# A change to a kernel

A Trainium2 kernel in Tile. Each change is traced through the code before it is run; then its result is given, and at the end why.

## The inputs

From the reference program:

~~~python
D_MODEL = 1024
BATCH = 1
SEQ = 512
DEPTH = 1
DEC_BATCH = 1
DEC_SEQ = 2048
PAST_LEN = 128
HEAD_DIM = 64
DIFF_HEADS = D_MODEL // (4 * HEAD_DIM)
DIFF_VDIM = 2 * HEAD_DIM
DIFF_WIDTH = DIFF_HEADS * DIFF_VDIM
SWA_HEADS = D_MODEL // (2 * HEAD_DIM)
SWA_KV_HEADS = SWA_HEADS // 4
SWA_GROUP = SWA_HEADS // SWA_KV_HEADS
SWA_WIDTH = SWA_HEADS * HEAD_DIM
MIX_WIDTH = DIFF_WIDTH + SWA_WIDTH
WINDOW = 128
BLOCK = 128
QBLOCK = 128
N_EXPERTS = 16
EXPERT_FF = 1024
CAPACITY_FACTOR = 2
ROPE_THETA = 10000.0
EPS = 1e-6
W_DQ = DIFF_HEADS * 2 * HEAD_DIM
W_DK = DIFF_HEADS * 2 * HEAD_DIM
W_DV = DIFF_WIDTH
W_SQ = SWA_HEADS * HEAD_DIM
W_SK = SWA_KV_HEADS * HEAD_DIM
W_SV = SWA_KV_HEADS * HEAD_DIM
IN_WIDTH = W_DQ + W_DK + W_DV + W_SQ + W_SK + W_SV
kernel_name = "hymba_diff_band_gqa_expert_choice_encoder"
_drawn_inputs = setup_inputs
def setup_inputs(seed: int = 0) -> dict:
    key = jax.random.key(seed)
    ks = jax.random.split(key, 24)
    f32 = jnp.float32
    nrm = lambda k, shape, s: jax.random.normal(k, shape, f32) * s
    gain = lambda k, shape: 1.0 + 0.05 * jax.random.normal(k, shape, f32)
    return {
        "x_prompt": nrm(ks[0], (BATCH, SEQ, D_MODEL), 1.0),
        "x_sample": nrm(ks[1], (DEC_BATCH, DEC_SEQ, D_MODEL), 1.0),
        "attn_norm": gain(ks[2], (DEPTH, D_MODEL)),
        "w_in": nrm(ks[3], (DEPTH, D_MODEL, IN_WIDTH), D_MODEL ** -0.5),
        "diff_q_norm": gain(ks[4], (DEPTH, HEAD_DIM)),
        "diff_k_norm": gain(ks[5], (DEPTH, HEAD_DIM)),
        "lambda_q1": nrm(ks[6], (DEPTH, HEAD_DIM), 0.1),
        "lambda_k1": nrm(ks[7], (DEPTH, HEAD_DIM), 0.1),
        "lambda_q2": nrm(ks[8], (DEPTH, HEAD_DIM), 0.1),
        "lambda_k2": nrm(ks[9], (DEPTH, HEAD_DIM), 0.1),
        "diff_subln": gain(ks[10], (DEPTH, DIFF_VDIM)),
        "swa_q_norm": gain(ks[11], (DEPTH, HEAD_DIM)),
        "swa_k_norm": gain(ks[12], (DEPTH, HEAD_DIM)),
        "swa_sink": nrm(ks[13], (DEPTH, SWA_HEADS), 0.5),
        "w_out": nrm(ks[14], (DEPTH, MIX_WIDTH, D_MODEL), MIX_WIDTH ** -0.5),
        "ffn_norm": gain(ks[15], (DEPTH, D_MODEL)),
        "w_router": nrm(ks[16], (DEPTH, D_MODEL, N_EXPERTS), D_MODEL ** -0.5),
        "w_gate": nrm(ks[17], (DEPTH, N_EXPERTS, D_MODEL, EXPERT_FF), D_MODEL ** -0.5),
        "w_up": nrm(ks[18], (DEPTH, N_EXPERTS, D_MODEL, EXPERT_FF), D_MODEL ** -0.5),
        "w_down": nrm(ks[19], (DEPTH, N_EXPERTS, EXPERT_FF, D_MODEL), EXPERT_FF ** -0.5),
    }
def setup_inputs(seed=0):
    import zlib
    import numpy as np
    out = dict(_drawn_inputs(seed))
    spreads = {}
    factors = {'lambda_q1': 87.24,
     'lambda_k2': 100.924,
     'swa_q_norm': 6.672,
     'swa_k_norm': 8.0,
     'swa_sink': 8.0,
     'lambda_k1': 3.313}
    for name, (base, spread) in spreads.items():
        noise = np.random.default_rng([zlib.crc32(name.encode()), seed]).standard_normal(out[name].shape)
        drawn = base * np.exp(spread * noise) if base else spread * noise
        out[name] = __import__('jax').numpy.asarray(drawn.astype(out[name].dtype))
    for name, factor in factors.items():
        out[name] = (out[name] * factor).astype(out[name].dtype)
    return out
~~~

## The kernel

This version passes the check below. Parts that the changes do not touch are left out, as marked.

~~~python
import math
from contextlib import ExitStack
import concourse.bass as bass
import concourse.tile as tile
from concourse import mybir
from concourse.masks import make_identity
F32 = mybir.dt.float32
F32R = mybir.dt.float32r
BF = mybir.dt.bfloat16
I32 = mybir.dt.int32
AF = mybir.ActivationFunctionType
OP = mybir.AluOpType
AX = mybir.AxisListType.X
PSUM = bass.MemoryType.PSUM
DRAM = bass.MemoryType.DRAM
P = 128
D = 1024
KD = D // P
HD = 64
NS, NP = 16, 4
NB = NS + NP
T = NB * P
HEADS = 4
E = 16
CS, CP = 256, 64
# ... lines 26 to 31 left out
class Plan:
# ... lines 33 to 39 left out
    def op(s, turn, engine, length, f, *args, r=(), w=(), ring=None):
        i = len(s.ops)
        deps = {s.last[k] for k in [*r, *w] if k in s.last}
        for k in w:
            deps |= s.readers.pop(k, set())
            s.last[k] = i
        for name, n, key in s.listed(ring):
            keys = s.rings.setdefault(name, [])
            if keys:
                deps |= set(keys[-1][1][:1])
            if len(keys) >= n:
                deps |= set(keys[-n][1])
            keys.append((key, []))
        for k in r:
            s.readers.setdefault(k, set()).add(i)
        for keys in s.rings.values():
            for key, users in keys:
                if key in r or key in w:
                    users.append(i)
        s.ops.append((engine, length, f, args, deps - {i}, turn))
        return i
    def run(s):
        n = len(s.ops)
        after = [[] for _ in range(n)]
# ... lines 64 to 68 left out
        for i in range(n):
            if not left[i]:
                wait.setdefault(s.ops[i][0], []).append(i)
        order = []
        for _ in range(n):
# ... lines 74 to 84 left out
            for j in after[i]:
# ... lines 86 to 88 left out
                if not left[j]:
                    wait.setdefault(s.ops[j][0], []).append(j)
        for t, i in sorted(order):
            s.ops[i][2](*s.ops[i][3])
def hybrid_encoder_kernel(tc, a, out_s, out_p):
    nc = tc.nc
    ctx = ExitStack()
    def pool(stack, name, bufs=1, space=None, side=None):
        if space is DRAM:
            return stack.enter_context(tc.tile_pool(name=name, bufs=bufs, space=space))
        kw = {} if space is None else {"space": space}
        if side is not None:
            kw["side"] = side
        return stack.enter_context(tc.tile_pool(name=name, bufs=bufs, reuse_waits="tile", **kw))
    with ctx:
# ... lines 104 to 107 left out
        q_d = dram.tile([HEADS, 2, P, T], F32, name="q_d")
        k_d = dram.tile([HEADS, 2, P, T], F32, name="k_d")
        v_d = dram.tile([T, 512], F32, name="v_d")
        do_d = dram.tile([T, 512], F32, name="do_d")
        so_d = dram.tile([512, T], F32, name="so_d")
# ... lines 113 to 117 left out
        ident = cst.tile([P, P], F32, name="ident")
# ... lines 119 to 133 left out
        def split_w(hi, lo, raw, gain=None):
            if gain is None:
                nc.scalar.activation(hi, raw, AF.Copy)
                nc.vector.tensor_sub(lo, raw, hi.bitcast(F32))
            else:
                nc.scalar.activation(hi, raw, AF.Copy, scale=gain)
                nc.vector.scalar_tensor_tensor(lo, raw, gain, hi.bitcast(F32), op0=OP.mult, op1=OP.subtract)
        def mm3(out, xh, xl, wh, wl, start, stop):
            nc.tensor.matmul(out, xh, wh, start=start, stop=False)
            nc.tensor.matmul(out, xh, wl, start=False, stop=False)
            nc.tensor.matmul(out, xl, wh, start=False, stop=stop)
        def posblk(b):
            return b if b < NS else b - NS
        with ExitStack() as st:
# ... lines 148 to 164 left out
                return [(p or xsp).tile([P, KD, P], F32R, name=f"x{c}", bufs=1 if p else 2) for c in "hl"]
# ... lines 166 to 181 left out
                raw = wr.tile([P, 4, 512], F32, name="wraw")
# ... lines 183 to 190 left out
                    t = xtp.tile([P, NS, HD], F32, name="cs", tag="xtok")
# ... lines 192 to 244 left out
                hl = wk.tile([P, HEADS, 2, P], F32R, name="hl")
# ... lines 246 to 248 left out
            def store_pairs(dst, q, b):
                pk = ps1.tile([P, HEADS, P], F32, name="pk", tag="pk")
                hl = split_pairs(pk, q, HEADS)
                nc.sync.dma_start(dst[:, :, :, b * P:(b + 1) * P].rearrange("h s p t -> p (h s) t"),
                                  hl.rearrange("p h s t -> p (h s) t").bitcast(F32))
            def zt(tag="z"):
                return ps.tile([P, 512], F32, name=tag, tag=tag)
# ... lines 256 to 293 left out
            cs = load_cs()
            raws.append(load_w(a["w_in"][1], 1, True))
            xt = load_xtok(0)
# ... lines 297 to 314 left out
            xt = load_xtok(1)
# ... lines 316 to 320 left out
            for k in range(KD):
                for b in range(2):
                    mm_k(Z[b, 1], X[b], W[1], k)
                if k == 2:
                    store_pairs(q_d, R[0, 0][0], 0)
                    stats(1, xt)
                    xt = load_xtok(2)
                    norm_now(1, 0)
                    rope_now(2, 0)
                if k == 5:
                    store_pairs(q_d, R[1, 0][0], 1)
                    stats(2, xt)
                    xt = load_xtok(3)
# ... lines 334 to 349 left out
            xt = load_xtok(4)
# ... lines 351 to 375 left out
            RING = 4
            SQ, SV, SM, RK, RQ, M8, PS, PT, PO, BO = ({} for _ in range(10))
            for b in range(3, NB):
# ... lines 379 to 410 left out
                if b + 2 < NB:
                    xt = load_xtok(b + 2)
# ... lines 413 to 418 left out
                if b == NB - 2:
                    cs = load_cs()
# ... lines 421 to 431 left out
            def values(b, z):
# ... lines 433 to 449 left out
            def store_k(b):
                t1, f, G = RK[b]
                kd = smp.tile([P, 2, 2, HD], F32, name="kd", bufs=2)
# ... lines 453 to 455 left out
            def store_k2(b):
# ... lines 457 to 460 left out
                tok = slice(sl * P, (sl + 1) * P)
# ... lines 462 to 484 left out
            def window(b):
                first, last = (0, NS - 1) if b < NS else (NS, NB - 1)
                lo_b, hi_b = max(b - 1, first), min(b + 1, last)
                return lo_b, hi_b - lo_b + 1
            def band_s(b, h):
                lo_b, nk = window(b)
                keys = slice(lo_b % RING * P, (lo_b % RING + nk) * P)
# ... lines 492 to 538 left out
                    PT[b, c] = ptp.tile([P, 2, 3, 2, P], F32R, name="pt")
                nc.scalar.activation(PT[b, c][:, 0, :nk, i], PS[b, h][:, :nk], AF.Copy)
            def band_l(b, h):
                nk = window(b)[1]
                c, i = divmod(h, 2)
                pt = PT[b, c]
                nc.vector.tensor_sub(pt[:, 1, :nk, i], PS.pop((b, h))[:, :nk], pt[:, 0, :nk, i].bitcast(F32))
            def band_v(b, c):
                lo_b, nk = window(b)
                g = c // 2
                pt = PT.pop((b, c))
                if c % 2 == 0:
                    PO[b, g] = ps1.tile([P, 2, 2, P], F32, name="po", tag="po")
# ... lines 552 to 557 left out
            def band_o(b, g, i):
                po = PO[b, g].rearrange("p c i t -> p (c i) t")
# ... lines 560 to 588 left out
            events = []
            clock = [0]
            def at(dt, f, *args):
                events.append((clock[0] + dt, len(events), f, args))
            def tick(dt):
                clock[0] += dt
                while True:
                    due = [e for e in events if e[2] is not None and e[0] <= clock[0]]
                    if not due:
                        return
                    e = min(due, key=lambda e: e[:2])
                    events[e[1]] = (e[0], e[1], None, None)
                    e[2](*e[3])
# ... lines 602 to 619 left out
            def band_ops(b, h):
                c, g, odd = h // 2, h // 4, h % 2
                s, m, t, pt, po, o = (b, h, "s"), (b, h, "m"), (b, h, "t"), (b, c, "pt"), (b, g, "po"), (b, g, "o")
# ... lines 623 to 642 left out
            def band(b):
                for h in range(8):
                    for dt, _, _, _, _, _, f, *args in band_ops(b, h):
                        at(5 * h + dt, f, b, *args)
            def drain():
                left = {(f, args) for _, _, f, args in events if f is not None}
                ops = [(40 * b + 5 * h + op[0], b, h, op) for b in range(NB - 3, NB) for h in range(8) for op in band_ops(b, h)]
                pl = Plan()
                for i, (e, d) in enumerate((("pe", 0.45), ("act", 1.0), ("dve", 1.1))):
                    pl.op(0, e, d, store_qi, NB - 1, i, w=[("q", NB - 1)])
                for _, b, h, (_, e, d, r, w, ring, f, *args) in sorted(ops, key=lambda op: op[0]):
                    if b > NB - 3 or (f, (b, *args)) in left:
                        pl.op(8 * b + h, e, d, f, b, *args, r=[*r, (b, "m8")], w=w, ring=ring)
# ... lines 656 to 661 stand in the diff
                next_x(1, i)
            part_k(0)
            xr[2] = load_xr(2)
            for b in range(1, NB):
                if b + 2 < NB:
                    xr[b + 2] = load_xr(b + 2)
                if b + 1 < NB:
                    for i in range(4):
                        at(4 + 8 * i, next_x, b + 1, i)
                if b >= 2:
                    band(b - 2)
                part_k(b)
                part_q(b)
# ... lines 675 to 690 stand in the diff
                        nc.sync.dma_start(t[r * HD:(r + 1) * HD, c].bitcast(F32), src[:, c])
            def load_keys(h):
                k = (kp1 if h % 2 else kp0).tile([P, 2, 2, NS * P], F32R, name="kd")
                load_k(k, k_d[h, :, :, :NS * P].rearrange("s (c d) t -> d c s t", d=HD))
                keys[h] = k
            def load_values(h):
                v = vp.tile([P, NS, P], F32, name="vd")
                nc.sync.dma_start(v, v_d[:NS * P, h * P:(h + 1) * P].rearrange("(b p) d -> p b d", p=P))
                values[h] = v
            def load_queries(h, i):
                q = queries[h, i] = qp.tile([P, 2, 4 * P], F32R, name="qd")
# ... lines 702 to 715 stand in the diff
                def __init__(u, n, h, i):
                    u.n, u.h, u.i, u.nb = n, h, i, NP if u.small else NS
                    u.S = {}
                def keys(u, c, hl, k0):
                    return keys[u.h][:, c, hl, k0:k0 + 512]
# ... lines 721 to 727 stand in the diff
                    c, half = divmod(j, 2)
                    s = u.S[j] = pss.tile([P, 1024], F32, name="s")
                    for jj in range(2):
                        u.qk(s[:, jj * 512:(jj + 1) * 512], c, half * 1024 + jj * 512)
                def m(u, j):
                    if j == 0:
                        u.mx = wk.tile([P, 2, 3], F32, name="cmx")
                    m = u.mx[:, j // 2]
                    nc.vector.tensor_reduce(m[:, j % 2:j % 2 + 1], u.S[j], axis=AX, op=OP.max)
                    if j % 2:
                        nc.vector.tensor_scalar(m[:, 2:], m[:, 0:1], m[:, 1:2], -SCALE, op0=OP.max, op1=OP.mult)
                def exp(u, j):
                    c, half = divmod(j, 2)
                    if j == 0:
# ... lines 742 to 748 stand in the diff
                    u.r = wk.tile([P, 2], F32, name="cr")
                    nc.vector.tensor_add(u.r, u.sm[:, :, 0], u.sm[:, :, 1])
                    u.ratio()
                def ratio(u):
# ... lines 753 to 755 left out
                def combine_v(u):
                    p0, p1 = (u.pr[c][:, :VW] for c in range(2))
                    nc.vector.scalar_tensor_tensor(p0, p1, u.r[:, 1:2], p0, op0=OP.mult, op1=OP.add)
                def combine_p(u, i):
                    p0, p1 = (u.pr[c] if u.small else u.pr[c][:, VW:] for c in range(2))
                    if i == 0:
                        nc.gpsimd.tensor_scalar(p1, p1, u.r[:, 1:2], 1.0, op0=OP.mult, op1=OP.mult)
                    else:
                        nc.gpsimd.tensor_tensor(p0, p0, p1, op=OP.add)
                def t(u, g):
                    u.pt = ps1.tile([P, 4, P], F32, name="cpt")
                    for j in range(4):
                        kb = 4 * g + j
# ... lines 769 to 779 stand in the diff
                def fin(u, i):
                    if i == 0:
                        u.o = wk.tile([P, P], F32, name="co")
                        nc.vector.tensor_scalar(u.o, u.po, u.rs[:, 0:1], None, op0=OP.mult)
                    elif i == 1:
                        u.ss = wk.tile([P, 3], F32, name="css")
                        nc.scalar.activation(wk.tile([P, P], F32, name="csq", bufs=2), u.o, AF.Square,
                                             accum_out=u.ss[:, 0:1])
                    elif i == 2:
# ... lines 789 to 793 left out
                def store(u, late):
                    b = u.i + (NS if u.small else 0)
                    (nc.gpsimd if late else nc.sync).dma_start(do_d[b * P:(b + 1) * P, u.h * P:(u.h + 1) * P], u.o)
                def plan(u, pl):
                    k, q = ("k", u.h), ("q", u.h, u.i // 4)
                    op = lambda kind, *a, **kw: pl.op(u.n + TURN[kind], *a, **kw)
                    s, m, p, r = ([(u, x, j) for j in range(4)] for x in "smpr")
                    for c in range(2):
                        for j in range(2 * c, 2 * c + 2):
                            op(f"q{j}", "pe", 0.87, u.q, j, r=[k, q], w=[s[j]], ring=("s", 3, s[j]))
# ... lines 804 to 810 stand in the diff
                    op("c", "pool", 2.9, u.combine_p, 1, r=[p[2], p[3]], w=[p[1]])
                    u.plan_out(op, ("v", u.h), p)
                def plan_out(u, op, v, p):
                    t, a, o, f = (u, "t"), (u, "a"), (u, "o"), (u, "f")
                    for g in range(u.nb // 4):
                        op(f"t{g}", "pe", 0.44, u.t, g, r=p[:1] if g == 0 else p[:2], w=[t], ring=("t", 1, t))
                        op(f"a{g}", "act", 0.5, u.tc, g, r=[t], w=[(a, g)], ring=None if g else ("a", 2, (a, g)))
                        op(f"o{g}", "pe", 0.87, u.pv, g, r=[(a, g), (a, 0), v], w=[o], ring=None if g else ("o", 1, o))
# ... lines 819 to 829 stand in the diff
                    u.mx = wk.tile([P, 2], F32, name="pmx")
# ... lines 831 to 891 stand in the diff
        slots = keep.tile([P, NS, E], F32, name="slots")
# ... lines 893 to 909 stand in the diff
            cmp = wk.tile([P, size], F32, name="cmp" + nm, tag="cmp" + nm, bufs=1).bitcast(BF)
            cmp = cmp[:, :nj * nb * E].rearrange("p (j b e) -> p j b e", j=nj, b=nb)
            t = wk.tile([P, nj, E], F32, name="t" + nm, bufs=1)
            r = wk.tile([P, E], I32, name="r" + nm, bufs=1)
            base = wk.tile([P, nj, E], I32, name="base" + nm, bufs=1)
            nc.vector.memset(th, 0)
            cf = cand.bitcast(F32)
            def over(x):
                return x[:, None, :].to_broadcast([P, nj, E])
            for i in range(30 // bits):
# ... lines 920 to 925 left out
                nc.vector.tensor_tensor(cmp, aff[:, None].to_broadcast([P, nj, nb, E]),
                                        cf[:, :, None, :].to_broadcast([P, nj, nb, E]), op=OP.is_ge)
                if i:
                    nc.vector.tensor_tensor(th, th, r, op=OP.bitwise_or)
                if bit:
# ... lines 931 to 938 stand in the diff
                with nc.allow_low_precision(reason="sums of at most seven equal powers of two are exact"):
                    nc.vector.tensor_reduce(r, t.rearrange("p j e -> p e j"), axis=AX, op=OP.add)
            nc.vector.tensor_tensor(th, th, r, op=OP.bitwise_or)
            thb = th.bitcast(F32)[:, None, :].to_broadcast([P, nb, E])
            m = wk.tile([P, 2, nb, E], BF, name="gteq" + nm, bufs=1)
            nc.vector.tensor_tensor(m[:, 0], aff, thb, op=OP.is_gt)
            nc.vector.tensor_tensor(m[:, 1], aff, thb, op=OP.is_equal)
            yield
            n = 2 * nb * E
# ... lines 948 to 954 stand in the diff
            nc.scalar.activation(run[0], sums(ones), AF.Copy)
            st, cur = 1, 0
            while st < nb:
                x, y = run[cur], run[1 - cur]
                eng.tensor_tensor(y[:, :, st:], x[:, :, st:], x[:, :, :nb - st], op=OP.add)
                eng.tensor_copy(y[:, :, :st], x[:, :, :st])
                st, cur = 2 * st, 1 - cur
            if nb == NS:
                for _ in range(3):
# ... lines 964 to 988 left out
        def w_load():
            i = state["load"]
            if i < len(chunks):
                raw = wrw.tile([P, 2048], F32, name="wraw")
                nc.sync.dma_start(raw, chunks[i])
                state["raw"][i] = raw
                state["load"] += 1
        def w_split():
            i = state["split"]
            if i < len(chunks):
                hi = wsp.tile([P, 2048], F32R, name="whi")
                lo = wsp.tile([P, 2048], F32R, name="wlo")
# ... lines 1001 to 1034 stand in the diff
            def slow(b):
# ... lines 1036 to 1042 stand in the diff
                lo = wk.tile([P, KD, P], F32R, name="ntl", bufs=1)
                split_w(hi, lo, pt)
# ... lines 1045 to 1059 stand in the diff
                out, n2d, r, aff = where(b)
                h = H[b]
                nc.sync.dma_start(out[r * P:(r + 1) * P, :], h)
                s = wk.tile([P, 3], F32, name="dst")
                n2 = wk.tile([P, D], F32, name="n2", bufs=1)
                nc.scalar.activation(n2, h, AF.Square, accum_out=s[:, 0:1])
                nc.vector.tensor_scalar(s[:, 1:2], s[:, 0:1], 1.0 / D, EPS, op0=OP.mult, op1=OP.add)
                pow_mhalf(s[:, 2:3], s[:, 1:2], 1)
                if slow(b):
                    nc.scalar.activation(n2, h, AF.Copy, scale=s[:, 2:3])
# ... lines 1070 to 1072 left out
                if b == NB - 1:
                    slot()
                nc.sync.dma_start(n2d[r * P:(r + 1) * P, :], n2)
# ... lines 1076 to 1082 stand in the diff
                                         start=(j == 0 and k == 0), stop=(j == 1 and k == KD - 1))
                lt = wk.tile([2 * E, P], F32, name="lt", bufs=1)
                nc.scalar.activation(lt, pr[:2 * E, :P], AF.Copy)
                RT[b] = pr, lt
            def router_2(b):
                out, n2d, r, aff = where(b)
                pr, lt = RT.pop(b)
                nc.tensor.transpose(pr[:, P:P + 2 * E], lt, ident[:2 * E, :2 * E])
                lg = wk.tile([P, E], F32, name="lg")
                sm = wk.tile([P, 4], F32, name="dsm")
                nc.vector.tensor_copy(lg, pr[:, P + E:P + 2 * E])
                nc.vector.tensor_add(lg, lg, pr[:, P:P + E])
                nc.vector.tensor_reduce(sm[:, 0:1], lg, axis=AX, op=OP.max)
                nc.vector.tensor_scalar(sm[:, 1:2], sm[:, 0:1], -1.0, None, op0=OP.mult)
# ... lines 1097 to 1124 stand in the diff
                if gens:
                    try:
# ... lines 1127 to 1158 stand in the diff
                    w_load()
                    w_load()
                if b == NB - 1:
                    w_split()
                    w_split()
                    w_load()
# ... lines 1165 to 1170 stand in the diff
            ps = pool(st, "psE", 2, PSUM)
            NT = NTOK
            groups = [(0, P), (P, P), (2 * P, CP)]
            class Exp:
                pass
            def onehot_s(x, b0=0, b1=NS):
                if b0 == 0:
                    x.oh = wk.tile([P, NS, CS], BF, name="oh", bufs=1)
                for b in range(b0, b1):
                    nc.vector.tensor_scalar(x.oh[:, b, :], iota_s, slots[:, b, x.e:x.e + 1], None, op0=OP.is_equal)
            def onehot_p(x):
                x.ohp = wk.tile([P, NP, 2 * CP], BF, name="ohp", bufs=1)
                for b in range(NP):
                    nc.vector.tensor_scalar(x.ohp[:, b, :], iota_p, slotp[:, b, x.e:x.e + 1], None, op0=OP.is_equal)
            def pick(x, g0, g1):
                e = x.e
                if g0 == 0:
# ... lines 1188 to 1194 stand in the diff
                    for b in range(nb):
                        lhs = x.oh[:, b, gi * P:(gi + 1) * P] if gi < 2 else x.ohp[:, b, :]
                        rhs = (auxs if gi < 2 else auxp)[:, b, e, :]
                        nc.tensor.matmul(pav[:, gi, :5], lhs, rhs, start=(b == 0), stop=(b == nb - 1))
                gs = slice(g0, g1)
# ... lines 1200 to 1212 left out
            def first_turn(x, q):
                if q < 4:
                    pt = ps.tile([P, 2, 2 * P], F32, name="pt0", tag=f"gu{q % 2}")
                    ks, ts = slice(2 * q, 2 * q + 2), slice(0, 2 * P)
                else:
                    pt = ps.tile([P, KD, CP], F32, name="pt0", tag="dn")
# ... lines 1219 to 1226 left out
            def turn(x, k):
                if k == 0:
                    new_x(x)
                pt = ps.tile([P, 512], F32, name="pt", bufs=1)
# ... lines 1231 to 1234 left out
            def gate_up(x, f, mid):
                wh, wl = state["w"].pop(x.e * 12 + f)
                wh = wh.rearrange("p (s k f) -> p s k f", s=2, f=P)
                wl = wl.rearrange("p (s k f) -> p s k f", s=2, f=P)
# ... lines 1239 to 1256 left out
            def down(x, half):
# ... lines 1258 to 1260 left out
                for gi in range(3):
                    p = ps.tile([P, 512], F32, name="dn")
                    for f in range(KD):
                        wh, wl = ws[f // 4]
# ... lines 1265 to 1309 left out
            for e in range(E):
# ... lines 1311 to 1313 left out
                x.hl = xp.tile([P, KD, 2 * P], F32R, name="hl", bufs=1)
# ... lines 1315 to 1332 left out
def _layout(inputs):
# ... lines 1334 to 1352 left out
    cs = np.stack([np.cos(ang), np.sin(ang) * sgn]).astype(np.float32)
# ... lines 1354 to 1370 left out
~~~

## The check

Each version is built for the chip and then run in the instruction-level simulator with its race detector on. The run must end, and the outputs must be finite and agree with the reference within bounds. A version can fail by a data race, a semaphore race, a deadlock, NaN or inf, wrong values, a read of memory that it has not written, or a refusal by the build. The simulator fills memory that was never written with NaN and refuses most reads of bytes that still belong to an earlier tile. Tile gives a tile its slot at its first write; tiles of one tag take their slots in the order in which the code first writes them, while other ready work may be reordered; a deadlock over slots is found when the kernel is built.

## Change 1, to the kernel above

~~~diff
--- before.py
+++ after.py
@@ -656,6 +656,7 @@
                     else:
                         pl.place(ring)
                 pl.run()
+                events.clear()
             part_q(0)
             store_pairs(k_d, R[NB - 1, 1][0], NB - 1)
             for i in range(4):
@@ -675,16 +676,18 @@
                 part_v(b)
             drain()
         wrw = pool(ctx, "wrE", 2, side="right")
+        stay = ExitStack()
+        kp1 = pool(stay, "kC1")
+        kp0 = pool(stay, "kC0")
+        mxp = pool(stay, "mxD", 2)
         with ExitStack() as st:
-            pp = pool(st, "pC", 3)
-            kp1 = pool(st, "kC1")
-            kp0 = pool(st, "kC0")
-            qp = pool(st, "qC", 4)
+            qp = pool(st, "qC", 2)
+            pp = pool(st, "pC", 2)
             vp = pool(st, "vC", 2)
             wk = pool(st, "wkC", 6)
             pss = pool(st, "psC", 3, PSUM)
             ps1 = pool(st, "psC1", 1, PSUM)
-            keys, values, queries = {}, {}, {}
+            keys, values, queries, prompts = {}, {}, {}, {}
             def load_k(t, src):
                 for r in range(2):
                     for c in range(2):
@@ -702,14 +705,16 @@
                 for s in range(2):
                     nc.sync.dma_start(q[s * HD:(s + 1) * HD].bitcast(F32),
                                       q_d[h, s, :, 4 * i * P:4 * (i + 1) * P].rearrange("(c d) t -> d c t", d=HD))
-            def load_prompt_keys():
-                k = kp1.tile([P, 2, 2 * HEADS, NP * P], F32R, name="kd")
-                load_k(k, k_d[:, :, :, NS * P:].rearrange("h s (c d) t -> d c (h s) t", d=HD))
-                keys["p"] = k
-            def load_prompt_values():
-                v = vp.tile([P, NP, HEADS * P], F32, name="vd")
-                nc.sync.dma_start(v, v_d[NS * P:, :].rearrange("(b p) d -> p b d", p=P))
-                values["p"] = v
+            def load_prompt(h):
+                t = pp.tile([P, 6, NP * P], F32R, name="ph")
+                k = t[:, :4].rearrange("p (c s) n -> p c s n", c=2)
+                load_k(k, k_d[h, :, :, NS * P:].rearrange("s (c d) t -> d c s t", d=HD))
+                for s in range(2):
+                    nc.sync.dma_start(t[s * HD:(s + 1) * HD, 4:].bitcast(F32),
+                                      q_d[h, s, :, NS * P:].rearrange("(c d) t -> d c t", d=HD))
+                v = pp.tile([P, NP, P], F32, name="pv")
+                nc.sync.dma_start(v, v_d[NS * P:, h * P:(h + 1) * P].rearrange("(b p) d -> p b d", p=P))
+                prompts[h] = k, t[:, 4:], v
             VW = 768
             class Unit:
                 small = False
@@ -721,7 +726,8 @@
                 def values(u, kb):
                     return values[u.h][:, kb, :]
                 def qk(u, s, c, k0):
-                    q = queries[u.h, (NS if u.small else u.i) // 4][:, c, u.i % 4 * P:(u.i % 4 + 1) * P]
+                    q = prompts[u.h][1] if u.small else queries[u.h, u.i // 4]
+                    q = q[:, c, u.i % 4 * P:(u.i % 4 + 1) * P]
                     for hl in range(2):
                         nc.tensor.matmul(s, q, u.keys(c, hl, k0), start=(hl == 0), stop=(hl == 1))
                 def q(u, j):
@@ -742,7 +748,7 @@
                         u.pr = {}
                         u.sm = wk.tile([P, 2, 2], F32, name="csum")
                     if half == 0:
-                        u.pr[c] = pp.tile([P, NS * P], F32, name=f"p{c}")
+                        u.pr[c] = pp.tile([P, NS * P], F32, name=f"p{c}", bufs=3 - c)
                     nc.scalar.activation(u.pr[c][:, half * 1024:(half + 1) * 1024], u.S.pop(j), AF.Exp,
                                          bias=u.mx[:, c, 2:], scale=SCALE, accum_out=u.sm[:, c, half:half + 1])
                 def sums(u):
@@ -769,11 +775,11 @@
                         nc.tensor.transpose(u.pt[:, j, :], u.pr[0][:, kb * P:(kb + 1) * P], ident)
                 def tc(u, g):
                     if g == 0:
-                        u.aT = pp.tile([P, NS, P], F32, name="aT", bufs=2)
+                        u.aT = pp.tile([P, u.nb, P], F32, name="aT", bufs=2)
                     nc.scalar.activation(u.aT[:, 4 * g:4 * g + 4, :], u.pt, AF.Copy)
                 def pv(u, g):
                     if g == 0:
-                        u.po = ps1.tile([P, P], F32, name="cpo")
+                        u.po = ps1.tile([P, 512], F32, name="cpo")[:, :P]
                     for j in range(4):
                         kb = 4 * g + j
                         nc.tensor.matmul(u.po, u.aT[:, kb, :], u.values(kb), start=(kb == 0), stop=(kb == u.nb - 1))
@@ -804,7 +810,7 @@
                             op(f"m{j}", "dve", 1.15 + 0.25 * (j % 2), u.m, j, r=[s[j]] + m[:j], w=[m[j]])
                         for j in range(2 * c, 2 * c + 2):
                             op(f"e{j}", "act", 1.1, u.exp, j, r=[s[j], m[2 * c], m[2 * c + 1]] + p[:j], w=[p[j]],
-                               ring=None if j % 2 else (f"p{c}", 3, p[j]))
+                               ring=None if j % 2 else (f"p{c}", 3 - c, p[j]))
                     op("r", "dve", 0.5, u.sums, r=p, w=[r[0]])
                     op("v", "dve", 0.95, u.combine_v, r=[r[0], p[2], p[3]], w=[p[0]])
                     op("c", "pool", 1.8, u.combine_p, 0, r=[r[0]], w=[p[2], p[3]])
@@ -819,11 +825,11 @@
                     for i, (e, d) in enumerate((("dve", 0.27), ("act", 0.3), ("dve", 0.13), ("pool", 0.5), ("dve", 0.27))):
                         op("f", e, d, u.fin, i, r=[o] if i == 0 else [], w=[f])
                     late = u.h == HEADS - 1 and u.i >= u.nb - 4
-                    op("f", "pool" if late else "sp", 1.1 if late else 0.1, u.store, late, r=[f])
+                    op("f", "pool" if late else "sp", 1.1 if late else 0.1, u.store, late, r=[f], w=[("st", u.n)])
             class Prompt(Unit):
                 small = True
                 def q(u):
-                    u.S = pss.tile([P, 2, 512], F32, name="s", tag="s")
+                    u.S = pss.tile([P, 2, 512], F32, name="s", bufs=1)
                     for c in range(2):
                         u.qk(u.S[:, c], c, 0)
                 def m(u):
@@ -831,61 +837,118 @@
                     nc.vector.tensor_reduce(u.mx, u.S, axis=AX, op=OP.max)
                     nc.vector.tensor_scalar(u.mx, u.mx, -SCALE, None, op0=OP.mult)
                 def keys(u, c, hl, k0):
-                    return keys["p"][:, c, 2 * u.h + hl]
+                    return prompts[u.h][0][:, c, hl]
                 def values(u, kb):
-                    return values["p"][:, kb, u.h * P:(u.h + 1) * P]
+                    return prompts[u.h][2][:, kb, :]
                 def exp(u):
-                    u.pr = [pp.tile([P, NS * P], F32, name=f"p{c}")[:, :NP * P] for c in range(2)]
+                    u.pr = [pp.tile([P, NP * P], F32, name=f"p{c}") for c in range(2)]
                     u.r = wk.tile([P, 2], F32, name="cr")
                     for c in range(2):
                         nc.scalar.activation(u.pr[c], u.S[:, c], AF.Exp, bias=u.mx[:, c:c + 1], scale=SCALE,
                                              accum_out=u.r[:, c:c + 1])
-                def plan(u, pl):
-                    s, m, p = (u, "s"), (u, "m"), (u, "p")
-                    op = lambda kind, *a, **kw: pl.op(u.n, *a, **kw)
-                    op("q", "pe", 0.87, u.q, r=["kp", ("q", u.h, NS // 4)], w=[s], ring=("s", 3, s))
-                    op("m", "dve", 1.3, u.m, r=[s], w=[m])
-                    op("e", "act", 1.2, u.exp, r=[s, m], w=[p], ring=[("p0", 3, p), ("p1", 3, p)])
-                    op("r", "dve", 0.35, u.ratio, w=[p])
-                    op("c", "pool", 0.75, u.combine_p, 0, w=[p])
-                    op("c", "pool", 1.2, u.combine_p, 1, w=[p])
-                    u.plan_out(op, "vp", [p])
+                def start(u):
+                    u.q()
+                    u.m()
+                    at(2, u.exp)
+                    at(3, u.ratio)
+                    for i in range(2):
+                        at(3, u.combine_p, i)
+                    at(11, u.t, 0)
+                    at(11, u.tc, 0)
+                    at(12, u.pv, 0)
+                    for i, dt in enumerate((12, 12, 14, 14, 16)):
+                        at(dt, u.fin, i)
+                    at(16, u.store, False)
+            def load_wo(c, h):
+                raw = wo_raw[c, h] = wrw.tile([P, 2048], F32, name="wraw")
+                nc.sync.dma_start(raw.rearrange("p (k n) -> p k n", k=4),
+                                  a["w_out"].rearrange("(k p) n -> p k n", p=P)[:, 4 * h:4 * h + 4, c * 512:(c + 1) * 512])
+            def new_wo(c):
+                wo[c] = (kp0, kp1)[c].tile([P, 2, KD, 512], F32R, name="wo", tag="kd")
+            def split_wo_h(c, h, k):
+                if h == k == 0:
+                    new_wo(c)
+                nc.scalar.activation(wo[c][:, 0, 4 * h + k], wo_raw[c, h][:, k * 512:(k + 1) * 512], AF.Copy)
+            def split_wo_l(c, h, k, eng):
+                eng.tensor_tensor(wo[c][:, 1, 4 * h + k], wo_raw[c, h][:, k * 512:(k + 1) * 512],
+                                  wo[c][:, 0, 4 * h + k].bitcast(F32), op=OP.subtract)
+            def load_mx(b):
+                tok = slice(b * P, (b + 1) * P)
+                mix = mxp.tile([P, 512], F32, name="mix")
+                nc.sync.dma_start(mix, do_d[tok, :])
+                mixT = mxp.tile([P, 4, P], F32, name="mixT")
+                nc.sync.dma_start(mixT, so_d[:, tok].rearrange("(k p) t -> p k t", p=P))
+                return mix, mixT
+            def load_res(b):
+                xt = mxp.tile([P, D], F32, name="xres")
+                nc.sync.dma_start(xt, a["x"][b * P:(b + 1) * P, :])
+                H[b] = xt
+            def mt_tiles():
+                return [mxp.tile([P, KD, P], F32R, name=f"mt{c}") for c in "hl"]
+            def first_mx():
+                MX[0], MX[1] = load_mx(0), load_mx(1)
+                load_res(0)
+            def first_t():
+                MT[0] = mt_tiles()
+                first["t"] = ps1.tile([P, 4, P], F32, name="cpt")
+                for k in range(4):
+                    nc.tensor.transpose(first["t"][:, k, :], MX[0][0][:, k * P:(k + 1) * P], ident)
+            def first_split(i):
+                src = first["t"] if i < 2 else MX[0][1]
+                hi, lo = (t[:, i // 2 * 4:i // 2 * 4 + 4] for t in MT[0])
+                if i % 2 == 0:
+                    nc.scalar.activation(hi, src, AF.Copy)
+                else:
+                    (nc.vector if i == 1 else nc.gpsimd).tensor_tensor(lo, src, hi.bitcast(F32), op=OP.subtract)
+            def first_out(k):
+                if k == 0:
+                    first["o"] = pss.tile([P, 1024], F32, name="s")[:, :512]
+                mm3(first["o"], MT[0][0][:, k, :], MT[0][1][:, k, :], wo[0][:, 0, k], wo[0][:, 1, k], k == 0, k == KD - 1)
+            def first_add():
+                nc.vector.tensor_add(H[0][:, :512], first["o"], H[0][:, :512])
+            H, N2, NT_, MT, MX, RT, first = ({} for _ in range(7))
+            wo, wo_raw = {}, {}
             TURN = dict(a0=-0.01, a1=-0.49, a2=0.61, a3=0.45, c=-1.42, e0=2.6, e1=2.66, e2=-0.18, e3=-0.49, f=-0.45, m0=0.03, m1=-3.4, m2=3.71, m3=1.29, o0=3.18, o1=1.34, o2=7.13, o3=1.53, q0=0.59, q1=1.65, q2=1.38, q3=-2.66, r=-0.28, t0=2.07, t1=-1.63, t2=1.25, t3=0.21, v=0.48)
             pl = Plan()
             def plan_queries(h, i):
-                pl.op(-1, "load", 2, load_queries, h, i, w=[("q", h, i)], ring=("qd", 4, ("q", h, i)))
+                pl.op(-1, "load", 2, load_queries, h, i, w=[("q", h, i)], ring=("qd", 2, ("q", h, i)))
             def plan_keys(h):
                 pl.op(-1, "load", 20, load_keys, h, w=[("k", h)], ring=(f"kd{h % 2}", 1, ("k", h)))
             def plan_values(h):
                 pl.op(-1, "load", 5, load_values, h, w=[("v", h)], ring=("vd", 2, ("v", h)))
-            pl.op(-1, "load", 8, load_prompt_keys, w=["kp"], ring=("kd1", 1, "kp"))
-            plan_queries(0, NS // 4)
-            plan_queries(1, NS // 4)
-            pl.op(-1, "load", 4, load_prompt_values, w=["vp"], ring=("vd", 2, "vp"))
-            plan_queries(2, NS // 4)
-            plan_queries(3, NS // 4)
+            stream = [(h, i) for h in range(HEADS) for i in range(NS // 4)]
+            plan_queries(*stream.pop(0))
             plan_keys(0)
-            stream = [(h, i) for h in range(HEADS) for i in range(NS // 4)]
-            n = 0
-            for h in range(HEADS):
-                for i in range(NP):
-                    Prompt(n, h, i).plan(pl)
-                    n += 1
-                if stream and h:
-                    plan_queries(*stream.pop(0))
             plan_values(0)
+            plan_queries(*stream.pop(0))
             plan_keys(1)
-            plan_queries(*stream.pop(0))
+            late = NS * (HEADS - 1)
             for h in range(HEADS):
                 for i in range(NS):
-                    Unit(n, h, i).plan(pl)
-                    n += 1
+                    if h * NS + i == late + NS - 1:
+                        pl.op(-1, "load", 2, first_mx, w=["mx"], r=[("st", late + i) for i in range(4)])
+                        pl.op(late + NS - 2, "pe", 0.44, first_t, r=["mx"], w=["mt"], ring=("t", 1, "mt"))
+                        for i, (e, d) in enumerate((("act", 0.5), ("dve", 0.6), ("act", 0.6), ("pool", 1.25))):
+                            pl.op(late + NS - 2, e, d, first_split, i, r=["mx", "mt"] + [("ms", i - 1)] * (i % 2), w=[("ms", i)])
+                    Unit(h * NS + i, h, i).plan(pl)
                     if i % 4 == 3 and stream:
                         plan_queries(*stream.pop(0))
                     if i == 3 and h + 1 < HEADS:
                         if h:
                             plan_keys(h + 1)
                         plan_values(h + 1)
+            for c in range(2):
+                for h in range(2):
+                    raw = ("wr", c, h)
+                    pl.op(-1, "load", 3, load_wo, c, h, w=[raw], ring=("wr", 2, raw))
+                    for k in range(0 if c else 4):
+                        hi, n = ("wh", h, k), late + 4 + 4 * h + k
+                        pl.op(n, "act", 0.6, split_wo_h, c, h, k, r=[raw, ("wh", 0, 0)], w=[hi], ring=None if h + k else ("kd0", 1, hi))
+                        pl.op(n, "pool", 1.25, split_wo_l, c, h, k, nc.gpsimd, r=[raw, hi], w=[("wl", h, k)])
+            for k in range(KD):
+                pl.op(late + NS + 8, "pe", 0.64, first_out, k, r=[("wl", 1, 3), ("ms", 3 if k > 3 else 1)], w=["out"],
+                      ring=None if k else ("s", 3, "out"))
+            pl.op(late + NS + 8, "dve", 0.6, first_add, r=["out", "mx"])
             pl.run()
         affs = keep.tile([P, NS, E], F32, name="affs")
         affp = keep.tile([P, NP, E], F32, name="affp")
@@ -893,17 +956,12 @@
         slotp = keep.tile([P, NP, E], F32, name="slotp")
         auxs = keep.tile([P, NS, E, 5], BF, name="auxs")
         auxp = keep.tile([P, NP, E, 5], BF, name="auxp")
-        wsp = pool(ctx, "wsE", 3)
-        tk = pool(ctx, "topk")
-        pst = pool(ctx, "psT", 1, PSUM)
+        tk = pool(ctx, "topk", side="right")
         bits = 3
         nj = (1 << bits) - 1
         steps = tk.tile([P, 30 // bits, nj], I32, name="steps")
-        for i in range(30 // bits):
-            for j in range(nj):
-                nc.gpsimd.memset(steps[:, i, j:j + 1], (j + 1) << (30 - bits * (i + 1)))
         def choose(aff, slot, nb, C, nm):
-            wk, ps = tk, pst
+            wk = tk
             th = wk.tile([P, E], I32, name="th" + nm, bufs=1)
             cand = wk.tile([P, nj, E], I32, name="cand" + nm, bufs=1)
             size = max(2 * nj, 16) * nb * E // 4
@@ -931,8 +989,7 @@
                     nc.vector.tensor_tensor(base, over(th), steps[:, i + 1, :, None].to_broadcast([P, nj, E]),
                                             op=OP.bitwise_or)
                 yield
-                cnt = ps.tile([P, 512], F32, name="cnt")
-                cv = cnt[:, :nj * E].rearrange("p (j e) -> p j e", e=E)
+                cv = small_ps()[:, :nj * E].rearrange("p (j e) -> p j e", e=E)
                 for b in range(nb):
                     nc.tensor.matmul(cv, ones, cmp[:, :, b, :], start=(b == 0), stop=(b == nb - 1))
                 nc.vector.tensor_scalar(t, cv, float(C), float(1 << bit), op0=OP.is_ge, op1=OP.mult)
@@ -948,7 +1005,7 @@
             run = wk.tile([P, size], F32, name="run" + nm, tag="cmp" + nm, bufs=1)
             run = [run[:, i * n:(i + 1) * n].rearrange("p (s b e) -> p s b e", s=2, b=nb) for i in range(2)]
             def sums(lhs):
-                x = ps.tile([P, 512], F32, name="cnt")[:, :n].rearrange("p (s b e) -> p s b e", s=2, e=E)
+                x = small_ps()[:, :n].rearrange("p (s b e) -> p s b e", s=2, e=E)
                 nc.tensor.matmul(x, lhs, m, start=True, stop=True)
                 return x
             eng = nc.gpsimd if nb == NS else nc.vector
@@ -1001,34 +1058,23 @@
                 split_w(hi, lo, state["raw"].pop(i))
                 state["w"][i] = (hi, lo)
                 state["split"] += 1
+        rest = ExitStack()
+        pp = pool(rest, "hD", 2, side="right")
         with ExitStack() as st:
             wp = pool(st, "wD")
-            mxp = pool(st, "mxD", 2)
             wk = pool(st, "wkD", 2)
-            ps = pool(st, "psD", 1, PSUM)
-            woh = wp.tile([P, KD, D], F32R, name="woh")
-            wol = wp.tile([P, KD, D], F32R, name="wol")
+            ps = pss = ps1 = pool(st, "psD", 1, PSUM)
+            def small_ps():
+                return ps.tile([P, 512], F32, name="cpo")
             ffn_g = wp.tile([P, D], F32, name="ffn_g")
             wrr = wp.tile([P, KD, E], F32, name="wrr")
             wrh = wp.tile([P, KD, 2, E], F32R, name="wrh")
-            def load_mx(b):
-                tok = slice(b * P, (b + 1) * P)
-                mix = mxp.tile([P, 512], F32, name="mix", bufs=3)
-                nc.sync.dma_start(mix, do_d[tok, :])
-                mixT = mxp.tile([P, 4, P], F32, name="mixT", bufs=3)
-                nc.sync.dma_start(mixT, so_d[:, tok].rearrange("(k p) t -> p k t", p=P))
-                return mix, mixT
-            def load_res(b):
-                xt = mxp.tile([P, D], F32, name="xres", bufs=3)
-                nc.sync.dma_start(xt, a["x"][b * P:(b + 1) * P, :])
-                H[b] = xt
             def split_m(mx):
-                hi = wk.tile([P, KD, P], F32R, name="mth")
-                lo = wk.tile([P, KD, P], F32R, name="mtl")
-                pt = ps.tile([P, KD, P], F32, name="dpt", bufs=2)
+                hi, lo = mt_tiles()
+                pt = ps.tile([P, 4, P], F32, name="cpt")
                 for k in range(4):
                     nc.tensor.transpose(pt[:, k, :], mx[0][:, k * P:(k + 1) * P], ident)
-                split_w(hi[:, :4], lo[:, :4], pt[:, :4])
+                split_w(hi[:, :4], lo[:, :4], pt)
                 nc.scalar.activation(hi[:, 4:], mx[1], AF.Copy)
                 nc.gpsimd.tensor_sub(lo[:, 4:], mx[1], hi[:, 4:].bitcast(F32))
                 return hi, lo
@@ -1036,7 +1082,7 @@
                 return NS <= b < NB - 1
             def split_n(b):
                 src = N2[b]
-                pt = ps.tile([P, KD, P], F32, name="dpt", bufs=2)
+                pt = ps.tile([P, KD, P], F32, name="dpt")
                 for k in range(KD):
                     nc.tensor.transpose(pt[:, k, :], src[:, k * P:(k + 1) * P], ident)
                 hi = wk.tile([P, KD, P], F32R, name="nth", bufs=1)
@@ -1045,15 +1091,13 @@
                 NT_[b] = hi, lo
             def where(b):
                 return (out_s, n2s_d, b, affs) if b < NS else (out_p, n2p_d, b - NS, affp)
-            H, N2, NT_, MT, MX, RT = ({} for _ in range(6))
-            def outproj(b, c, at):
+            def outproj(b, c):
                 mh, ml = MT[b]
                 cs = slice(c * 512, (c + 1) * 512)
                 o = ps.tile([P, 512], F32, name="do", bufs=2)
                 for k in range(KD):
-                    mm3(o, mh[:, k, :], ml[:, k, :], woh[:, k, cs], wol[:, k, cs], k == 0, k == KD - 1)
-                    for f in at.get(k, ()):
-                        f()
+                    mm3(o, mh[:, k, :], ml[:, k, :], wo[c][:, 0, k], wo[c][:, 1, k], k == 0, k == KD - 1)
+                    tick(1)
                 h = H[b]
                 nc.vector.tensor_add(h[:, cs], o, h[:, cs])
             def norm2(b):
@@ -1076,7 +1120,7 @@
                 N2[b] = n2
             def router(b):
                 nh, nl = NT_[b]
-                pr = ps.tile([P, 512], F32, name="dr")
+                pr = small_ps()
                 for j, n in enumerate((nh, nl)):
                     for k in range(KD):
                         nc.tensor.matmul(pr[:2 * E, :P], wrh[:, k].rearrange("p s e -> p (s e)"), n[:, k, :],
@@ -1097,28 +1141,12 @@
                 nc.scalar.activation(lg, lg, AF.Exp, bias=sm[:, 1:2], accum_out=sm[:, 2:3])
                 nc.vector.reciprocal(sm[:, 3:4], sm[:, 2:3])
                 nc.vector.tensor_scalar(aff[:, r, :], lg, sm[:, 3:4], None, op0=OP.mult)
-            MX[0] = load_mx(0)
-            MX[1] = load_mx(1)
-            load_res(0)
             bcast_row(ffn_g, a["ffn_norm"], D)
             nc.sync.dma_start(wrr, a["w_router"].rearrange("(k p) e -> p k e", p=P))
-            wo_raw = []
-            def load_wo(c, h):
-                raw = wrw.tile([P, 2048], F32, name="wraw")
-                nc.sync.dma_start(raw.rearrange("p (k n) -> p k n", k=4),
-                                  a["w_out"].rearrange("(k p) n -> p k n", p=P)[:, 4 * h:4 * h + 4, c * 512:(c + 1) * 512])
-                return raw
-            def split_wo(raw, c, h):
+            for h in range(2):
                 for k in range(4):
-                    cs = slice(c * 512, (c + 1) * 512)
-                    split_w(woh[:, 4 * h + k, cs], wol[:, 4 * h + k, cs], raw[:, k * 512:(k + 1) * 512])
-            wo_raw = [load_wo(0, h) for h in range(2)]
-            MT[0] = split_m(MX[0])
-            for h in range(2):
-                split_wo(wo_raw[h], 0, h)
-            wo_raw = [load_wo(1, h) for h in range(2)]
-            for h in range(2):
-                split_wo(wo_raw[h], 1, h)
+                    split_wo_h(1, h, k)
+                    split_wo_l(1, h, k, nc.vector)
             split_w(wrh[:, :, 0, :], wrh[:, :, 1, :], wrr)
             gens = []
             def slot():
@@ -1127,32 +1155,52 @@
                         next(gens[0])
                     except StopIteration:
                         gens.pop(0)
+            for h in range(2):
+                load_prompt(h)
+            for i in range(30 // bits):
+                for j in range(nj):
+                    at(40 + i, nc.gpsimd.memset, steps[:, i, j:j + 1], (j + 1) << (30 - bits * (i + 1)))
             for b in range(NB + 1):
                 if b + 2 < NB:
                     MX[b + 2] = load_mx(b + 2)
                 if b + 1 < NB:
                     load_res(b + 1)
-                if b < NB:
-                    outproj(b, 0, {2: [slot]})
+                if b == 0:
+                    for j in range(HEADS * NP):
+                        at(14 + 18 * j, lambda j=j: Prompt(0, j // NP, j % NP).start())
+                    for h in range(2, HEADS):
+                        at(72 * h - 50, load_prompt, h)
+                if b == NS + 1:
+                    rest.close()
+                    wsp = pool(ctx, "wsE", 3, side="right")
+                if b >= 1:
+                    if slow(b - 1):
+                        at(12, split_n, b - 1)
+                    if b < NB:
+                        t = 15 if slow(b - 1) else 13
+                        at(t, router, b - 1)
+                        at(t + 2, router_2, b - 1)
+                    if b == NS:
+                        at(16, lambda: gens.append(choose(affs, slots, NS, CS, "s")))
+                at(3, slot)
+                at(10, slot)
+                if b < NB - 1:
+                    at(17, slot)
+                if b == 0:
+                    tick(8)
+                elif b < NB:
+                    outproj(b, 0)
                 if b >= 1 and not slow(b - 1):
                     split_n(b - 1)
+                tick(1)
                 if b + 1 < NB:
                     MT[b + 1] = split_m(MX[b + 1])
-                slot()
+                tick(1)
                 if b < NB:
-                    at = {}
-                    if b:
-                        k = 4 if slow(b - 1) else 2
-                        at = {1: [lambda: split_n(b - 1)]} if slow(b - 1) else {}
-                        at[k] = [lambda: router(b - 1)]
-                        at[k + 2] = [lambda: router_2(b - 1)]
-                    if b == NS:
-                        at[5] = [lambda: gens.append(choose(affs, slots, NS, CS, "s"))]
-                    if b < NB - 1:
-                        at[6] = at.get(6, []) + [slot]
-                    outproj(b, 1, at)
+                    outproj(b, 1)
                     norm2(b)
                 else:
+                    tick(8)
                     router(b - 1)
                     router_2(b - 1)
                 if b == NB - 3:
@@ -1165,6 +1213,10 @@
                     w_load()
             gate_parts(affs, auxs, NS, "s")
             gate_parts(affp, auxp, NP, "p")
+        stay.close()
+        pst = pool(ctx, "psT", 1, PSUM)
+        def small_ps():
+            return pst.tile([P, 512], F32, name="cnt")
         with ExitStack() as st:
             wk = pool(st, "wkE", 2)
             xp = pool(st, "xE", 2)
@@ -1188,7 +1240,7 @@
                     x.idx = wk.tile([P, 3], I32, name="idx")
                     x.gate = wk.tile([P, 3], F32, name="gate")
                     x.xes = {}
-                pa = pst.tile([P, 512], F32, name="cnt")
+                pa = small_ps()
                 pav = pa[:, :24].rearrange("p (g c) -> p g c", g=3)
                 for gi in range(g0, g1):
                     nb = NS if gi < 2 else NP
~~~

### Trace

1. The diff, hunk by hunk.
 - `events.clear()` ends `drain`.
 - Pools: `stay` holds `kC1`, `kC0`, `mxD` on the left. `qC` goes from 4 to 2 bufs and `pC` from 3 to 2.
 - `load_prompt(h)` replaces the whole-prompt loads: one `ph` tile [P, 6, 512] and one `pv` tile [P, 4, 128].
 - `p0`/`p1` get bufs 3 and 2 (`3 - c`); `aT` is [P, u.nb, P]; `cpo` is widened to a bank; the store op gains `w=[("st", u.n)]`.
 - `Prompt` moves from the plan to timed events in phase D. `first_*` and `load_wo`/`split_wo_*` are added to the plan of phase C, whose loop over `h, i` is rewritten.
 - `topk` moves to the right side; `cnt` becomes `small_ps()`.
 - Phase D: new right pool `hD`, PSUM pool `psD` retagged, `outproj` ticks, `wsE` opened at `b == NS + 1`.
 - `stay.close()`, then `pst` and a second `small_ps` for phase E.

2. Events. `at` stores `len(events)` as an index, and `events[e[1]] = ...` uses it. After `clear()` the list restarts at 0, so index and position agree. The old `at = {}` that rebound the name is gone. Closed.

3. PSUM banks. Phase C: `s` 3 × 4096 B is 6 banks, `cpt` 1, `cpo` 1, total 8. Phase D: `cpt` 1, `cpo` 1, `s` 2 (bufs=1), `dpt` 2, `do` 2, total 8. Both fit the 8 banks that the Trainium skill's PSUM page gives.

4. Prompt loads. `k = t[:, :4]` viewed as [P, 2, 2, 512] receives `src[:, c]` of [64, 2, 512] for both halves. `t[s*HD:..., 4:]` is [64, 2, 512], matching `q_d[h, s, :, 2048:]` as d c t. Keys, queries and values each have a writer under the name that reads them. Closed.

5. Timing of the prompt units in D. One iteration is 8 + 1 + 1 + 8 = 18 ticks, `b == 0` included through `tick(8)`. Unit j starts at 14 + 18j and stores at 30 + 18j. Block 16 needs j = 12, stored at 246; `load_mx(16)` is issued at b = 14, time 252. Block 19 needs j = 15, stored at 300; `load_mx(19)` is at 306. `rest.close()` at b = 17 (306) follows the last use of `hD`. `ph` has 2 bufs: head 2 loads at 94, after head 0's last `pv` at 80; head 3 at 166, after head 1's at 152. Closed.

6. Tag `cpo` (1 buf) in D. A prompt unit writes and reads it at phase 8 of an iteration. `router` to `router_2` holds it over 13–15 or 15–17. `slot` runs at 3, 10 and 17, and at 17 `router_2` has the lower event index, so it runs first. No tile is first written while an earlier one still has untraced users. Closed.

7. `wo[0]` in `kp0`: [P, 2, 8, 512] is 32768 B, the same as the key tile [P, 2, 2, 2048]. Its ring entry `("kd0", 1, hi)` depends on the users of `("k", 2)`, all planned by then. `wo_raw` uses ring `wr` of 2, with (1,0) waiting for the splits of (0,0). `nc.gpsimd` in `first_split` takes i = 3 only, where `src` is `MX[0][1]` in SBUF. Legal.

8. The rewritten loop of phase C. `for i in range(NS):` opens with `if h * NS + i == late + NS - 1:`, where late = 48. It is true only at h = 3, i = 15. Inside, the list `[("st", late + i) for i in range(4)]` is a comprehension with its own `i`. The next statement is not: `for i, (e, d) in enumerate((("act", 0.5), ("dve", 0.6), ("act", 0.6), ("pool", 1.25))):` assigns the same function-level `i`. Question: what does `Unit(h * NS + i, h, i).plan(pl)` receive afterwards?
 - First trip, h = 0, i = 0: the condition is false, `Unit(0, 0, 0)`.
 - A middle trip, h = 3, i = 3: `Unit(51, 3, 3)`.
 - Last trip, h = 3, i = 15: the inner loop leaves i = 3, so `Unit(51, 3, 3)` is planned again. `Unit(63, 3, 15)` is never built.
 Nothing restores `i` before that line. The suspicion stands.

9. Direct consequence in data: the store writes `do_d[b*P:..., u.h*P:...]` with b = u.i. For rows 1920–2047, columns 384–511, no unit writes `do_d`. `load_mx(15)` would read bytes that were never written.

10. Consequence in slots. The repeated unit reads `queries[3, 0]` through `queries[u.h, u.i // 4]`. `qC` now has 2 bufs. Two queries are popped before the loop, then one at each i % 4 == 3:
 - (3,0) is stream index 12, popped at the 11th such point;
 - (3,2) is index 14, popped at the 13th, after h = 3, i = 3;
 - (3,3) is index 15, popped after h = 3, i = 7.
 So (3,2) follows (3,0) in the plan's `qd` ring of 2. Its ring dependency was formed then, from the users of (3,0) known at that time: units 48–51. The repeated unit is planned later and is not in that list.

11. Could the plan place the repeated unit's `q` early, since its turn is 51 + TURN? Its ring is `("s", 3, s[j])`. `deps |= set(keys[-1][1][:1])` makes it follow the first user of the previous `s` key, which belongs to unit 62. Unit 62 needs (3,3), and the same ring chain passes units 56–59, which need (3,2). The repeated read of tile (3,0) is therefore emitted after the write of (3,2).

12. What Tile makes of it: a tile's release waits for all its accessors. The first write of (3,2) waits for the release of (3,0), hence for the repeated unit's matmuls. Those matmuls first-write `s` tiles, and tiles of that tag are first written in code order over 3 slots. They come behind the `s` tiles of units 56–59, whose matmuls read (3,2). The cycle is: load of (3,2) → repeated `q` → `s` tiles of units 56–59 → load of (3,2). Reordering other ready work cannot break it, as each edge is a slot or data dependency.

13. Remaining places. `rest`, then `wsE`, open and close in stack order on the right side: `hD` is on top of `topk` when closed. `stay` closes after `wD` and `wkD`. `mix` and `xres` with 2 bufs hold at most two live tiles. `MT` holds b and b + 1. Nothing else is met earlier.

14. Weighing. The clobbered `i` is certain on every schedule. It yields two faults: a slot cycle over `qd`, met at build, and the unwritten part of `do_d`, met only if a run began. The slot cycle comes first, so the forecast is that the build reports a deadlock; the unwritten read is the second possibility.

Verdict before the run: it deadlocks (chance of passing: 3 in 100).

### Result

The version produced NaN or inf.

~~~text
NonfiniteError: do_d_68 has 16384 nan elements, 25%
~~~

## Trying a fix

Steps 8 and 9 hold: the inner `for i, (e, d)` loop replaces `i` 15 with 3, so `Unit(63, 3, 15)` is missing. The 16384 NaNs are its 128 × 128 block; 25% makes the read 128 × 512, one `do_d[tok, :]` load. Renaming the inner index restores the unit.

~~~diff
--- before.py
+++ after.py
@@ -929,6 +929,6 @@
                         pl.op(-1, "load", 2, first_mx, w=["mx"], r=[("st", late + i) for i in range(4)])
                         pl.op(late + NS - 2, "pe", 0.44, first_t, r=["mx"], w=["mt"], ring=("t", 1, "mt"))
-                        for i, (e, d) in enumerate((("act", 0.5), ("dve", 0.6), ("act", 0.6), ("pool", 1.25))):
-                            pl.op(late + NS - 2, e, d, first_split, i, r=["mx", "mt"] + [("ms", i - 1)] * (i % 2), w=[("ms", i)])
+                        for j, (e, d) in enumerate((("act", 0.5), ("dve", 0.6), ("act", 0.6), ("pool", 1.25))):
+                            pl.op(late + NS - 2, e, d, first_split, j, r=["mx", "mt"] + [("ms", j - 1)] * (j % 2), w=[("ms", j)])
                     Unit(h * NS + i, h, i).plan(pl)
                     if i % 4 == 3 and stream:
~~~

With `j` inside, the last trip plans `Unit(63, 3, 15)`, which reads `queries[3, 3]` and writes the missing block of `do_d`; the four splits keep their arguments and keys. No tile grows. The plan's order near its end changes, and blocks 15 to 19, the close of `hD` and phase E may hide a second fault, since the run stopped at the NaN. The printed slot and event counts fit, so a pass is likelier. Chance of passing: 85 in 100.

The patched version passed the check.

The run confirms that the patched version passes; it was not run on a chip. The rename cures the fault: `i` is still 15 at `Unit(h * NS + i, h, i).plan(pl)`, and the four `first_split` ops keep their arguments and keys. It gives up no overlap and no part of the change. The comprehension over `("st", late + i)` has its own `i` and needs no mending. The risks named for phases D and E did not show in the run.

## Why change 1 failed

The deciding rule is Python's scoping, seen in the code: a `for` statement binds its variable in the enclosing function, while a comprehension keeps its own. Before the change, this planning loop held no inner loop, so `i` reached the `Unit` line intact. A chip would be harmed: that attention block is never computed, so stale DRAM bytes would enter the projection.

The trace in hindsight. Steps 8 and 9 hold. The wrong steps are 10, which says that "(3,2) takes the slot of (3,0)", and 12: from "a tile's release waits for all its accessors" it derives a slot cycle over `qd` and says that "Reordering other ready work cannot break it". The message refutes it, since a deadlock over slots would have ended the build, and this version ran until `do_d` was read. The deduction stacked an emission order, taken from the ring dependencies in `Plan.op`, on the assumption that (3,2) takes the slot of (3,0). Which link fails, the message does not show.

Step 14 then ranked this chain above a hole that follows from printed lines alone. The hole needed no builder behaviour: no other unit stores there, `load_mx(15)` reads it, and never-written memory holds NaN. Step 14 should have put step 9 first. The patched version plans no unit twice, so the supposed cycle has no origin there.

To carry over. When a change nests a loop inside a planning loop, check that the inner variable does not rebind an outer one used afterwards, and count which units are then missing. Rank the unwritten block that the code proves above a slot cycle that rests on assumed builder behaviour.
